# A change to a kernel

A Trainium2 kernel in raw Bass. Each change is traced through the code before it is run; then its result is given, and at the end why.

## The inputs

From the reference program:

~~~python
D_MODEL = 2048
BATCH = 1
SEQ = 256
DEPTH = 2
N_MIXERS = 2
N_ATTN_LAYERS = (DEPTH + N_MIXERS - 1) // N_MIXERS
N_POOL_LAYERS = DEPTH // N_MIXERS
HEAD_DIM = 64
N_HEADS = D_MODEL // HEAD_DIM
N_KV_HEADS = N_HEADS // 8
GQA_GROUP = N_HEADS // N_KV_HEADS
WINDOW = 128
BLOCK = WINDOW
N_BUCKETS = 32
MAX_DISTANCE = 128
POOL_WINDOWS = (2, 4, 8, 16)
N_POOL_GROUPS = len(POOL_WINDOWS)
POOL_GROUP_DIM = D_MODEL // N_POOL_GROUPS
D_FF = 5632
CONV_WIDTH = 3
EPS = 1e-6
NEG_INF = -1e30
kernel_name = "hybrid_swa_sink_pool_convffn"
_drawn_inputs = setup_inputs
def setup_inputs(seed: int = 0) -> dict:
    key = jax.random.key(seed)
    ks = jax.random.split(key, 16)
    f32 = jnp.float32
    qkv_out = (N_HEADS + 2 * N_KV_HEADS) * HEAD_DIM
    return {
        "x": jax.random.normal(ks[0], (BATCH, SEQ, D_MODEL), f32),
        "norm_mix": 1.0 + 0.05 * jax.random.normal(ks[1], (DEPTH, D_MODEL), f32),
        "norm_ffn": 1.0 + 0.05 * jax.random.normal(ks[2], (DEPTH, D_MODEL), f32),
        "rel_bias": 0.5 * jax.random.normal(ks[3], (N_HEADS, N_BUCKETS), f32),
        "attn_w_qkv": jax.random.normal(ks[4], (N_ATTN_LAYERS, D_MODEL, qkv_out), f32) * D_MODEL ** -0.5,
        "attn_q_gain": 1.0 + 0.05 * jax.random.normal(ks[5], (N_ATTN_LAYERS, HEAD_DIM), f32),
        "attn_k_gain": 1.0 + 0.05 * jax.random.normal(ks[6], (N_ATTN_LAYERS, HEAD_DIM), f32),
        "attn_sinks": 0.5 * jax.random.normal(ks[7], (N_ATTN_LAYERS, N_HEADS), f32),
        "attn_w_o": jax.random.normal(ks[8], (N_ATTN_LAYERS, N_HEADS * HEAD_DIM, D_MODEL), f32) * (N_HEADS * HEAD_DIM) ** -0.5,
        "pool_w": jax.random.normal(ks[9], (N_POOL_LAYERS, N_POOL_GROUPS, POOL_GROUP_DIM, POOL_GROUP_DIM), f32) * POOL_GROUP_DIM ** -0.5,
        "pool_scale": 1.0 + 0.05 * jax.random.normal(ks[10], (N_POOL_LAYERS, D_MODEL), f32),
        "ffn_w_up": jax.random.normal(ks[11], (DEPTH, D_MODEL, 2 * D_FF), f32) * D_MODEL ** -0.5,
        "ffn_conv_w": jax.random.normal(ks[12], (DEPTH, CONV_WIDTH, 2 * D_FF), f32) * CONV_WIDTH ** -0.5,
        "ffn_conv_b": 0.02 * jax.random.normal(ks[13], (DEPTH, 2 * D_FF), f32),
        "ffn_w_down": jax.random.normal(ks[14], (DEPTH, D_FF, D_MODEL), f32) * D_FF ** -0.5,
    }
def setup_inputs(seed=0):
    import zlib
    import numpy as np
    out = dict(_drawn_inputs(seed))
    spreads = {}
    factors = {'attn_q_gain': 4.557, 'attn_k_gain': 4.439, 'attn_sinks': 26.7, 'ffn_conv_b': 3.003}
    for name, (base, spread) in spreads.items():
        noise = np.random.default_rng([zlib.crc32(name.encode()), seed]).standard_normal(out[name].shape)
        drawn = base * np.exp(spread * noise) if base else spread * noise
        out[name] = __import__('jax').numpy.asarray(drawn.astype(out[name].dtype))
    for name, factor in factors.items():
        out[name] = (out[name] * factor).astype(out[name].dtype)
    return out
~~~

## The kernel

This version passes the check below. Parts that the changes do not touch are left out, as marked.

~~~python
from contextlib import ExitStack
import concourse.bass as bass
from concourse import mybir
F32 = mybir.dt.float32
F32R = mybir.dt.float32r
I32 = mybir.dt.int32
ALU = mybir.AluOpType
ACT = mybir.ActivationFunctionType
AX = mybir.AxisListType
ds = bass.ds
P = 128
SLOTS = 4
UNIT_K = 4
UNIT_N = 512
# ... lines 15 to 17 left out
RSQRT_STEPS = 12
# ... lines 19 to 22 left out
def build_trunk(nc, x_in, norm_mix, norm_ffn, rel_bias, w_qkv, q_gain, k_gain, sinks, w_o, w_pool,
                pool_scale, w_up, conv_w, conv_b, w_down, bucket_onehot, pool_maps, out):
    T, D = x_in.shape[1], x_in.shape[2]
    DH = q_gain.shape[1]
    NH = sinks.shape[1]
    NB = rel_bias.shape[1]
    NKV = (w_qkv.shape[2] // DH - NH) // 2
    F = w_down.shape[1]
    KC = D // P
    FC = F // P
    TT = T // P
    DG = D // UNIT_N
    FG = F // UNIT_N
    PART = KC // UNIT_K
    WHOLE_PARTS = FG // PART
    LAST_PART = FG - WHOLE_PARTS * PART
    assert (T, TT, DG, NKV, KC, LAST_PART) == (256, 2, 4, 4, 16, 3) and NH == 8 * NKV and NH == NB == 32 and 2 * DH == P
    TURN_KV, TURN_Q0, TURN_WO = 0, 1, 1 + NKV
    TURN_FFN = [TURN_WO + DG, 0]
    PART_TURNS = 2 * PART + DG
    FFN_TURNS = WHOLE_PARTS * PART_TURNS + 2 * LAST_PART + DG * LAST_PART // UNIT_K
# ... lines 44 to 55 left out
    STEP_CHUNKS = [0, 8, 11, 14, KC]
    LAST_STEP_CHUNKS = [0, 6, 8, 10, KC - 4]
    PARTS = [PART] * WHOLE_PARTS + [LAST_PART]
    FIRST_UNITS = [(half, kq) for kq in range(UNIT_K) for half in range(2)]
# ... lines 60 to 74 left out
    def place(name, shape, dt=F32):
        n = 4
        for d in shape[1:]:
            n *= d
        t = nc.alloc_sbuf_tensor_at(name, [P] + list(shape[1:]), dt, offset=place_at[0])
        place_at[0] += (n + 31) // 32 * 32
        return t
    x_t = place("x_t", [P, KC, T])
    h_hl = place("h_hl", [P, KC, 2 * T], F32R)
    g_at = place_at[0]
    g_hl = place("g_hl", [P, KC, 2 * T], F32R)
    raw = place("raw", [P, SLOTS, UNIT_K, UNIT_N])
    w_hi = place("w_hi", [P, SLOTS, UNIT_K, UNIT_N], F32R)
    w_lo = place("w_lo", [P, SLOTS, UNIT_K, UNIT_N], F32R)
# ... lines 89 to 94 stand in the diff
    token_rstd = place("token_rstd", [P, TT])
    q_gain_col = place("q_gain_col", [P, 1])
    k_gain_col = place("k_gain_col", [P, 1])
# ... lines 98 to 100 left out
    x_rows = place("x_rows", [P, TT, D])
# ... lines 102 to 106 left out
    onehot = place("onehot", [P, P])
    bias_rows = place("bias_rows", [P, BIAS_ROW])
    taps_early = place("taps_early", [P, 2, 4, 2 * FC])
# ... lines 110 to 116 stand in the diff
    v_rows = place("v_rows", [P, TT, NKV, DH])
    v_group = place("v_group", [P, TT, 1, DH])
    o_rows = place("o_rows", [P, 4, DH])
    bias_b = place("bias_b", [P, 4, 2 * P])
# ... lines 121 to 126 stand in the diff
    sink_arg = place("sink_arg", [P, 2, 4])
    sink_exp = place("sink_exp", [P, 2, 4])
    row_den = place("row_den", [P, 2, 4])
    row_rinv = place("row_rinv", [P, 2, 4])
# ... lines 131 to 137 stand in the diff
    tail = place("tail", [P, 4, T])
    pre = place("pre", [P, 4, T])
    y_gate = place("y_gate", [P, 4, T])
# ... lines 141 to 151 left out
    with ExitStack() as ctx:
        ps = ctx.enter_context(nc.psum_tensor("ps", [P, 8, UNIT_N], F32))
        def sem(name):
            return ctx.enter_context(nc.semaphore(name))
        raw_landed = [sem(f"raw_landed{s}") for s in range(SLOTS)]
        hi_split, lo_split, units_done = sem("hi_split"), sem("lo_split"), sem("units_done")
        x_landed = [sem(f"x_landed{i}") for i in range(4)]
        params_landed, cols_landed, table_landed = sem("params_landed"), sem("cols_landed"), sem("table_landed")
        table_turned = sem("table_turned")
        ident_zero, ident_ready = sem("ident_zero"), sem("ident_ready")
        gains_landed, gains_turned, gains_ready = sem("gains_landed"), sem("gains_turned"), sem("gains_ready")
        params_turned, params_ready = sem("params_turned"), sem("params_ready")
        x_turned, x_copied = sem("x_turned"), sem("x_copied")
        bias_filled, bias_built, bias_stored = sem("bias_filled"), sem("bias_built"), sem("bias_stored")
        bias_landed = [sem("bias_landed_a"), sem("bias_landed_b")]
        ssq_done, rstd_ready, sink_ready = sem("ssq_done"), sem("rstd_ready"), sem("sink_ready")
# ... lines 168 to 176 stand in the diff
        probs_turned, probs_t_act, probs_t_dve = sem("probs_turned"), sem("probs_t_act"), sem("probs_t_dve")
        pv_done, o_ready, o_turned, o_hi, o_lo = sem("pv_done"), sem("o_ready"), sem("o_turned"), sem("o_hi"), sem("o_lo")
        tail_copied, banks_added = sem("tail_copied"), sem("banks_added")
        x_added = sem("x_added")
        squared, ssq_reduced, ssq_local_ready, ssq_all_ready, token_scale = sem("squared"), sem("ssq_reduced"), sem("ssq_local_ready"), sem("ssq_all_ready"), sem("token_scale")
        pre_scaled, tap_mid, tap_prev, conv_done = sem("pre_scaled"), sem("tap_mid"), sem("tap_prev"), sem("conv_done")
        silu_done, gated, g_hi, g_lo = sem("silu_done"), sem("gated"), sem("g_hi"), sem("g_lo")
        taps_landed = sem("taps_landed")
        pool_map_landed, z_ready, pooled = sem("pool_map_landed"), sem("z_ready"), sem("pooled")
        token_sums_turned, mixer_scale = sem("token_sums_turned"), sem("mixer_scale")
        out_turned, out_copied = sem("out_turned"), sem("out_copied")
        out_stored = [sem("out_stored_even"), sem("out_stored_odd")]
        block = ctx.enter_context(nc.Block())
        @block.sync
        def _(sp):
            sp.dma_start(gain_rows[0:2 * KC, :], norm_mix.rearrange("l (c p) -> (l c) p", p=P)).then_inc(gains_landed, 16)
            sp.dma_start(gain_rows[2 * KC:4 * KC, :], norm_ffn.rearrange("l (c p) -> (l c) p", p=P)).then_inc(gains_landed, 16)
            sp.dma_start(gain_rows[4 * KC:5 * KC, :], pool_scale[0].rearrange("(c p) -> c p", p=P)).then_inc(gains_landed, 16)
# ... lines 195 to 202 left out
            for kq in range(4):
                if kq + 1 < 4:
                    load_x(kq + 1)
                load(TURN_KV, kq, qkv_v[:, 4 * kq:4 * kq + 4, D:D + UNIT_N], first=True)
            with sp.Fori(0, NKV) as g:
                for kq in range(4):
                    load(TURN_Q0 + g, kq, qkv_v[:, 4 * kq:4 * kq + 4, ds(g * UNIT_N, UNIT_N)])
            with sp.Fori(0, DG) as j:
                for kq in range(4):
                    load(TURN_WO + j, kq, wo_v[:, 4 * kq:4 * kq + 4, ds(j * UNIT_N, UNIT_N)])
            def load_up(layer, turn, f):
                for half in range(2):
                    for kq in range(4):
                        load(turn + half, kq, up_v[layer][:, 4 * kq:4 * kq + 4, ds(f * UNIT_N + half * F, UNIT_N)])
            for layer in range(2):
                for part, size in enumerate(PARTS):
                    turn = part_start(layer, part)[0]
                    if (layer, part) == (1, 0):
                        for n, (half, kq) in enumerate(FIRST_UNITS):
                            load(turn + n // SLOTS, n % SLOTS, up_v[layer][:, 4 * kq:4 * kq + 4, half * F:half * F + UNIT_N])
                        for half in range(2):
                            for kq in range(4):
                                load(turn + 2 + half, kq, up_v[layer][:, 4 * kq:4 * kq + 4, UNIT_N + half * F:2 * UNIT_N + half * F])
                    with sp.Fori(first_in_loop(layer, part), size) as i:
                        load_up(layer, i * 2 + turn, i + part * PART)
                    if part < WHOLE_PARTS:
                        with sp.Fori(0, DG) as j:
                            for kq in range(4):
                                load(j + (turn + 2 * PART), kq,
                                     down_v[layer][:, part * KC + 4 * kq:part * KC + 4 * kq + 4, ds(j * UNIT_N, UNIT_N)])
                    else:
                        for n, (j, kq) in enumerate(LAST_UNITS):
                            k = part * KC + 4 * kq
                            load(turn + 2 * size + n // SLOTS, n % SLOTS, down_v[layer][:, k:k + 4, j * UNIT_N:(j + 1) * UNIT_N])
# ... lines 237 to 239 left out
            for j in range(DG):
                sp.wait_ge(out_copied, j + 1)
                sp.dma_start(out_v[:, :, j * UNIT_N:(j + 1) * UNIT_N],
                             (y_gate if j % 2 == 0 else y_val)[:].rearrange("p a t -> p (a t)").rearrange(
                                 "p (t d) -> p t d", t=TT)).then_inc(out_stored[j % 2], 16)
            for b in range(2):
                sp.wait_ge(out_stored[b], 16 * (DG // 2))
        @block.gpsimd
        def _(pool):
            nc.gpsimd.memset(ident[:], 0.0).then_inc(ident_zero, 1)
            nc.gpsimd.memset(mirror[:], 0.0).then_inc(ident_zero, 1)
            nc.gpsimd.memset(ones[:], 1.0).then_inc(ident_zero, 1)
            pool.wait_ge(ident_zero, 3)
            nc.gpsimd.affine_select(out=ident[:], in_=ident[:], compare_op=ALU.not_equal, fill=1.0, base=0,
                                    pattern=[[-1, P]], channel_multiplier=1).then_inc(ident_ready, 1)
            nc.gpsimd.affine_select(out=mirror[:], in_=mirror[:], compare_op=ALU.not_equal, fill=1.0, base=1 - P,
                                    pattern=[[1, P]], channel_multiplier=1).then_inc(ident_ready, 1)
            for l in range(2):
                pool.dma_start(conv_rows[0:2 * FC, l, 0:3, :], conv_w[l].rearrange("k (c p) -> c k p", p=P)).then_inc(params_landed, 16)
# ... lines 259 to 261 left out
            for r in range(2):
                pool.dma_start(q_gain_col[r * DH:(r + 1) * DH, :], q_gain.rearrange("a d -> d a"), allow_slow_non_contiguous=True).then_inc(cols_landed, 16)
                pool.dma_start(k_gain_col[r * DH:(r + 1) * DH, :], k_gain.rearrange("a d -> d a"), allow_slow_non_contiguous=True).then_inc(cols_landed, 16)
            pool.dma_start(sink[:], sinks.broadcast_to([P, NH])).then_inc(cols_landed, 16)
# ... lines 266 to 270 left out
            def load_bias(g, half):
                src = bass.AP(tensor=bias_rows_dram, offset=(g * 8 + 4 * half) * BIAS_ROW,
                              ap=[[1, P], [BIAS_ROW, 4], [1, 2 * P]])
                pool.dma_start(bias_ab[half][:], src).then_inc(bias_landed[half], 16)
            for half in range(2):
                if half == 1:
                    pool.wait_ge(k_rows_ready, TT)
                load_bias(0, half)
            with pool.Fori(1, NKV) as g:
# ... lines 280 to 282 left out
            pool.wait_ge(biased, 4 * NKV)
            pool.wait_ge(banks_added, 1)
            pool.dma_start(taps[:].rearrange("p l k c -> p (l k c)"), taps_dram.ap()[:, :]).then_inc(taps_landed, 16)
            for layer in range(2):
                if layer == 1:
                    pool.wait_ge(units_done, SLOTS * part_start(0, WHOLE_PARTS)[0])
                    pool.dma_start(pool_map[:].rearrange("p g t -> p (g t)"), pool_maps).then_inc(pool_map_landed, 16)
                pool.wait_ge(ssq_local_ready, (DG - 1) * (1 if layer == 0 else 3))
                if layer == 1:
                    pool.wait_ge(token_scale, RSQRT_STEPS)
                nc.gpsimd.partition_all_reduce(ssq_all[:], ssq_local[:], P, bass.bass_isa.ReduceOp.add).then_inc(ssq_all_ready, 1)
        @block.scalar
        def _(act):
# ... lines 296 to 301 left out
            def split_hi(turn, slot, first=False):
                act.wait_ge(raw_landed[slot], 16 * (turn + 1))
                if not first:
                    act.wait_ge(units_done, SLOTS * turn + (slot + 1 - SLOTS))
                nc.scalar.copy(w_hi[:, slot], raw[:, slot]).then_inc(hi_split, 1)
            def write_h_hi(chunks, gain_at):
                for k in chunks:
                    last = nc.scalar.activation(h_hl[:, k, 0:T], x_t[:, k, :], ACT.Identity, scale=gains[:, gain_at + k:gain_at + k + 1])
# ... lines 310 to 317 left out
            for tt in range(TT):
                nc.scalar.activation(g_hl[:, 4 * tt:4 * tt + 4, :].rearrange("p c t -> p (c t)"), x_rows[:, tt, :], ACT.Square,
                                     accum_out=token_ssq[:, tt:tt + 1]).then_inc(ssq_done, 1)
            for s in range(SLOTS):
                split_hi(TURN_Q0, s)
            act.wait_ge(rstd_ready, RSQRT_STEPS)
            act.wait_ge(bias_stored, 32)
            act.wait_ge(units_done, SLOTS * TURN_Q0)
            for tt in range(TT):
                nc.scalar.activation(v_rows[:, tt].rearrange("p h d -> p (h d)"), ps[:, 2 + tt, NKV * DH:2 * NKV * DH],
# ... lines 328 to 345 stand in the diff
            for tt in range(TT):
                act.wait_ge(k_turned, tt + 1)
# ... lines 348 to 357 stand in the diff
                    b, lo = s % 2, P * (1 - s % 2)
                    act.wait_ge(neg_max_ready, 4 * g + (s + 1))
                    for j in range(4):
# ... lines 361 to 364 left out
                def turned_out(s):
                    half, tt = divmod(s, 2)
                    act.wait_ge(o_turned, 4 * g + (s + 1))
                    c0 = 4 * g + 2 * half
                    nc.scalar.copy(g_hl[:, ds(c0, 2) if not last else slice(c0, c0 + 2), tt * P:(tt + 1) * P],
                                   ps[:, 7, 0:2 * P].rearrange("p (c q) -> p c q", c=2)).then_inc(o_hi, 1)
# ... lines 371 to 377 stand in the diff
                    kb = 1 - s % 2
                    nc.scalar.copy(probs_t[:, kb], ps[:, 4 + kb, :].rearrange("p (h q) -> p h q", h=4)).then_inc(probs_t_act, 1)
                    if s < 3 and not last:
                        split_hi(turn + 1, s)
                    if s in (1, 2) and last:
                        split_hi(turn + 1, s - 1)
# ... lines 384 to 391 stand in the diff
                split_hi(turn + 1, 3)
            with act.Fori(0, NKV - 1) as g:
                attend(g, TURN_Q0 + 1 + g, False)
            attend(NKV - 1, TURN_WO, True)
            def square_x(group, n):
# ... lines 397 to 400 left out
                nc.scalar.activation(squares_for(n)[:], x_t[:, 4 * group:4 * group + 4, :], ACT.Square).then_inc(squared, 1)
            for j in range(DG):
# ... lines 403 to 407 left out
                write_h_hi(range(4 * j, 4 * j + 4), 2 * KC)
            def copy_tail(group, end_unit, banks):
                act.wait_ge(units_done, end_unit)
                act.wait_ge(banks_added, group)
                nc.scalar.copy(tail[:], ps[:, banks:banks + 4, T:2 * T]).then_inc(tail_copied, 1)
            def mlp_group(turn, group, it, chunk0, split=0):
# ... lines 414 to 424 left out
                nc.scalar.copy(g_hl[:, chunk0:chunk0 + 4, 0:T] if isinstance(chunk0, int) else g_hl[:, ds(chunk0, 4), 0:T], y_val[:]).then_inc(g_hi, 1)
# ... lines 426 to 438 left out
            for layer in range(2):
# ... lines 440 to 453 left out
                for n, (j, kq) in enumerate(LAST_UNITS):
# ... lines 455 to 463 left out
                    elif kq == LAST_PART - 1:
# ... lines 465 to 468 left out
                        if layer == 0:
                            act.wait_ge(x_added, X_LAST[0] + j + 1)
                            square_x(j, DG + j)
                            write_h_hi(range(4 * j, 4 * j + 4), KC)
                if layer == 0:
                    def finish(j):
                        act.wait_ge(x_added, X_POOL + j + 1)
                        write_h_hi(range(4 * j, 4 * j + 4), 3 * KC)
                    def scale_z(j):
                        act.wait_ge(units_done, SLOTS * TURN_POOL + j + 1)
                        for tt in range(TT):
                            last = nc.scalar.activation(z_rows[:, tt, j * UNIT_N:(j + 1) * UNIT_N], ps[:, 2 * j + tt, :],
                                                        ACT.Identity, scale=token_rstd[:, tt:tt + 1])
                        last.then_inc(z_ready, 1)
                    split_hi(TURN_POOL + 1, 0)
                    act.wait_ge(mixer_scale, RSQRT_STEPS)
# ... lines 485 to 501 left out
        def _(dve):
# ... lines 503 to 505 left out
            def write_h_lo(j, gain_at, n):
                dve.wait_ge(h_hi_ready, n + 1)
                for k in range(4 * j, 4 * j + 4):
                    last = nc.vector.scalar_tensor_tensor(h_hl[:, k, T:2 * T], x_t[:, k, :], gains[:, gain_at + k:gain_at + k + 1],
                                                          h_hl[:, k, 0:T].bitcast(F32), ALU.mult, ALU.subtract)
                last.then_inc(h_ready, 1)
            def mean_rsqrt(total, count, v, r, done, at):
                n = [0]
                def then(ins):
                    n[0] += 1
                    ins.then_inc(done, 1)
                    dve.wait_ge(done, at + n[0])
                mean, t = v
                then(nc.vector.tensor_scalar(mean, total, 1.0 / count, EPS, ALU.mult, ALU.add))
                then(nc.vector.tensor_scalar(t.bitcast(I32), mean.bitcast(I32), 1, None, ALU.arith_shift_right))
                then(nc.vector.tensor_scalar(r.bitcast(I32), t.bitcast(I32), -1.0, float(RSQRT_SEED), ALU.mult, ALU.add))
                for _ in range(3):
                    then(nc.vector.scalar_tensor_tensor(t, r, -0.5, r, ALU.mult, ALU.mult))
                    then(nc.vector.tensor_tensor(t, t, mean, ALU.mult))
# ... lines 525 to 530 stand in the diff
                for i in (2 * j, 2 * j + 1):
                    dve.wait_ge(x_turned, i + 1)
                    nc.vector.tensor_copy(x_t[:, 2 * i:2 * i + 2, :].rearrange("p c t -> p (c t)"), ps[:, X_BANKS[i], :]).then_inc(x_copied, 1)
# ... lines 534 to 547 left out
            nc.vector.tensor_scalar(q_gain_col[:], q_gain_col[:], DH ** -0.5, None, ALU.mult)
            nc.vector.tensor_scalar(neg_sink[:], sink[:], -1.0, None, ALU.mult).then_inc(sink_ready, 1)
            dve.wait_ge(ssq_done, TT)
            mean_rsqrt(token_ssq[:], D, (token_mean[:, 0], token_mean[:, 1]), token_rstd[:], rstd_ready, 0)
            split_lo(TURN_Q0, 0)
            split_lo(TURN_Q0, 1)
# ... lines 554 to 558 left out
            split_lo(TURN_Q0, 2)
            split_lo(TURN_Q0, 3)
            for tt in range(TT):
                dve.wait_ge(kv_squared, tt + 1)
                nc.vector.tensor_reduce(head_ssq[:, tt, 0:NKV], probs[:, tt, :].rearrange("p (h d) -> p h d", h=NKV), AX.X, ALU.add).then_inc(kv_summed, 1)
# ... lines 564 to 596 stand in the diff
                nc.vector.tensor_copy(v_group[:], v_rows[:, :, ds(g, 1) if not last else slice(g, g + 1), :]).then_inc(v_group_ready, 1)
                def bias_and_max(s):
                    half, tt = divmod(s, 2)
                    b, lo = s % 2, P * (1 - tt)
                    heads = (lambda t: t[:, ds(8 * g + 4 * half, 4)] if not last else t[:, 8 * g + 4 * half:8 * g + 4 * half + 4])
# ... lines 602 to 606 left out
                    for j in range(4):
                        i, o = divmod(j, 2)
                        h = 4 * half + 2 * o + i
                        last_op = nc.vector.scalar_tensor_tensor(probs[:, j, lo:], ps[:, 2 + i, 2 * P * o + lo:2 * P * (o + 1)],
                                                                 head_rinv[:, tt, h:h + 1], bias_ab[half][:, j, lo:], ALU.mult, ALU.add)
                    last_op.then_inc(biased, 1)
                    dve.wait_ge(biased, 4 * g + (s + 1))
                    nc.vector.tensor_reduce(row_max[:, b, :], probs[:, :, lo:], AX.X, ALU.max).then_inc(maxed, 1)
                    dve.wait_ge(maxed, 4 * g + (s + 1))
                    nc.vector.scalar_tensor_tensor(by_bank(neg_max[:, b, :]), by_bank(row_max[:, b, :]), -1.0,
                                                   heads(neg_sink).rearrange("p (o i) -> p i o", i=2), ALU.mult, ALU.min).then_inc(neg_max_ready, 1)
                    dve.wait_ge(neg_max_ready, 4 * g + (s + 1))
                    nc.vector.tensor_tensor(by_bank(sink_arg[:, b, :]), by_bank(neg_max[:, b, :]),
                                            heads(sink).rearrange("p (o i) -> p i o", i=2), ALU.add).then_inc(sink_arg_ready, 1)
                def denominators(s):
                    b = s % 2
                    dve.wait_ge(exp_done, 4 * g + (s + 1))
                    nc.vector.tensor_tensor(row_den[:, b, :], row_sum[:, b, :], sink_exp[:, b, :], ALU.add).then_inc(den_ready, 1)
                    dve.wait_ge(den_ready, 4 * g + (s + 1))
                    nc.vector.reciprocal(row_rinv[:, b, :], row_den[:, b, :]).then_inc(rinv_ready, 1)
                def normalise_out(s):
# ... lines 628 to 630 left out
                    nc.vector.tensor_tensor(o_rows[:].rearrange("p (o i) d -> p o i d", i=2),
                                            ps[:, 6, 0:4 * DH].rearrange("p (o i d) -> p o i d", o=2, i=2),
                                            row_rinv[:, b, :].rearrange("p (i o) -> p o i", i=2).unsqueeze(3).broadcast_to([P, 2, 2, DH]),
                                            ALU.mult).then_inc(o_ready, 1)
                def out_lo(s):
                    half, tt = divmod(s, 2)
                    c0 = 4 * g + 2 * half
                    chunks = ds(c0, 2) if not last else slice(c0, c0 + 2)
                    dve.wait_ge(o_hi, 4 * g + (s + 1))
                    nc.vector.tensor_tensor(g_hl[:, chunks, T + tt * P:T + (tt + 1) * P], ps[:, 7, 0:2 * P].rearrange("p (c q) -> p c q", c=2),
                                            g_hl[:, chunks, tt * P:(tt + 1) * P].bitcast(F32), ALU.subtract).then_inc(o_lo, 1)
                bias_and_max(0)
# ... lines 643 to 649 stand in the diff
                        dve.wait_ge(probs_turned, 4 * g + (s + 1))
                        nc.vector.tensor_copy(probs_t[:, 1], ps[:, 5, :].rearrange("p (h q) -> p h q", h=4)).then_inc(probs_t_dve, 1)
# ... lines 652 to 659 stand in the diff
                    if s in (1, 2) and last:
                        split_lo(turn + 1, s - 1)
                    if s < 3:
# ... lines 663 to 670 left out
            with dve.Fori(0, NKV - 1) as g:
                attend(g, TURN_Q0 + 1 + g, False)
            attend(NKV - 1, TURN_WO, True)
            def sum_squares(n):
# ... lines 675 to 681 left out
                nc.vector.tensor_reduce((ssq_part if n % DG else ssq_local)[:], squares_for(n)[:].rearrange("p c t -> p t c"), AX.X, ALU.add).then_inc(ssq_reduced, 1)
                if n % DG:
                    dve.wait_ge(ssq_reduced, n + 1)
                    nc.vector.tensor_tensor(ssq_local[:], ssq_local[:], ssq_part[:], ALU.add).then_inc(ssq_local_ready, 1)
            def token_rsqrt(n):
                dve.wait_ge(ssq_all_ready, n + 1)
                mean_rsqrt(ssq_all[:], D, (ssq_mean[:, 0], ssq_mean[:, 1]), rstd[:], token_scale, n * RSQRT_STEPS)
            for j in range(DG):
# ... lines 690 to 692 left out
                dve.wait_ge(units_done, SLOTS * (TURN_WO + j + 1))
                x_group = x_t[:, 4 * j:4 * j + 4, :].rearrange("p c t -> p (c t)")
                nc.vector.tensor_tensor(x_group, x_group, ps[:, 2 * j:2 * j + 2, :].rearrange("p b n -> p (b n)"), ALU.add).then_inc(banks_added, 1)
                dve.wait_ge(banks_added, j + 1)
                sum_squares(j)
                write_h_lo(j, 2 * KC, DG + j)
            token_rsqrt(0)
            dve.wait_ge(taps_landed, 16)
            def add_banks(layer, group, banks):
                dve.wait_ge(tail_copied, group + (1 - DG - layer))
                nc.vector.tensor_tensor(pre[:], ps[:, banks:banks + 4, 0:T], tail[:], ALU.add).then_inc(banks_added, 1)
                dve.wait_ge(banks_added, group + 1)
            def conv(layer, group, banks, n, y, chunk0, norm=None):
# ... lines 706 to 710 left out
                nc.vector.tensor_tensor(pre[:], pre[:], rstd[:].unsqueeze(1).broadcast_to([P, 4, T]), ALU.mult).then_inc(pre_scaled, 1)
                dve.wait_ge(pre_scaled, n + 1)
                def tap(k, c):
                    return taps[:, layer, k, ds(chunk0 + c, 1)]
                for c in range(4):
                    last = nc.vector.tensor_scalar(y[:, c, :], pre[:, c, :], tap(2, c), tap(3, c), ALU.mult, ALU.add)
# ... lines 717 to 725 left out
            def gate_values(it, chunks):
                dve.wait_ge(conv_done, 2 * it + 2)
                dve.wait_ge(silu_done, it + 1)
                nc.vector.tensor_tensor(y_val[:], y_val[:], y_gate[:], ALU.mult).then_inc(gated, 1)
# ... lines 730 to 749 left out
            def add_last_to_x(layer):
                dve.wait_ge(units_done, SLOTS * (TURN_FFN[layer] + FFN_TURNS))
                x_group = x_t[:, 4 * (DG - 1):4 * DG, :].rearrange("p c t -> p (c t)")
                nc.vector.tensor_tensor(x_group, x_group, ps[:, 4:6, :].rearrange("p b n -> p (b n)"), ALU.add).then_inc(banks_added, 1)
                dve.wait_ge(banks_added, GROUP_FFN[layer] + FFN_GROUPS)
            def add_to_x(layer, group, banks, chunks, x_steps):
                add_banks(layer, group, banks)
                x_group = x_t[:, chunks, :]
                nc.vector.tensor_tensor(x_group, x_group, pre[:], ALU.add).then_inc(x_added, 1)
# ... lines 759 to 812 left out
        def _(pe):
            pe.wait_ge(ident_ready, 2)
            pe.wait_ge(gains_landed, 16 * 3)
            nc.tensor.transpose(ps[:, 0, 0:5 * KC], gain_rows[0:5 * KC, :], ident[0:5 * KC, 0:5 * KC]).then_inc(gains_turned, 1)
# ... lines 817 to 837 left out
            def turn_x(j):
# ... lines 839 to 842 left out
                for tt in range(TT):
                    for c in range(4):
                        last = nc.tensor.transpose(ps[:, OUT_BANKS[j] + tt, c * P:(c + 1) * P], x_t[:, 4 * j + c, tt * P:(tt + 1) * P], ident[:])
                last.then_inc(out_turned, 1)
            def rows_chunk(turn, c, bank0):
                slot, k = divmod(c, UNIT_K)
                if k == 0:
                    pe.wait_ge(lo_split, SLOTS * turn + (slot + 1))
                for tt in range(TT):
                    a_hi, a_lo = h_hl[:, c, tt * P:(tt + 1) * P], h_hl[:, c, T + tt * P:T + (tt + 1) * P]
                    o = ps[:, bank0 + tt, :]
                    nc.tensor.matmul(o, a_hi, w_hi[:, slot, k, :], start=(c == 0), stop=False)
                    nc.tensor.matmul(o, a_hi, w_lo[:, slot, k, :], start=False, stop=False)
                    last = nc.tensor.matmul(o, a_lo, w_hi[:, slot, k, :], start=False, stop=(c == KC - 1))
                if k == UNIT_K - 1:
                    last.then_inc(units_done, 1)
            def rows_unit(turn, kq, bank0):
                for k in range(UNIT_K):
                    rows_chunk(turn, 4 * kq + k, bank0)
            def narrow_chunk(turn, slot, k, act_hl, chunk, bank0, first, ended):
                if k == 0:
                    pe.wait_ge(lo_split, SLOTS * turn + (slot + 1))
                for c in range(4):
                    o = ps[:, bank0 + c // 2, (c % 2) * T:(c % 2 + 1) * T]
                    hi, lo = w_hi[:, slot, k, c * P:(c + 1) * P], w_lo[:, slot, k, c * P:(c + 1) * P]
                    clears = first and c % 2 == 0
                    nc.tensor.matmul(o, hi, act_hl[:, chunk, 0:T], start=clears, stop=False, skip_group_check=True)
                    nc.tensor.matmul(o, hi, act_hl[:, chunk, T:2 * T], start=False, stop=False, skip_group_check=True)
                    last = nc.tensor.matmul(o, lo, act_hl[:, chunk, 0:T], start=False, stop=ended, skip_group_check=True)
                if k == UNIT_K - 1:
                    last.then_inc(units_done, 1)
            def wo_chunk(turn, c, bank0):
                narrow_chunk(turn, c // UNIT_K, c % UNIT_K, g_hl, c, bank0, c == 0, c == KC - 1)
            def unit(turn, slot, act_hl, chunk0, banks, first, ended):
# ... lines 877 to 888 left out
                last.then_inc(units_done, 1)
            turn_in(0)
            turn_in(1)
            for kq in range(4):
                if kq < 2:
                    turn_in(kq + 2)
# ... lines 895 to 923 stand in the diff
                    r, i, o = DH * (a % 2), a % 2, a // 2
                    out_cols = slice(2 * P * o + P * (1 - tt), 2 * P * (o + 1))
                    last = nc.tensor.matmul(ps[:, 2 + i, out_cols], q_t[r:r + DH, 2 * half + o, tt * P:(tt + 1) * P],
                                            k_group[r:r + DH, 0, 0:P * (tt + 1)], start=True, stop=True)
                last.then_inc(scores_done, 1)
            def attend(g, turn, run_chunk, last_group):
                def turn_probs(s):
# ... lines 931 to 935 left out
                    for kb in range(1 - s % 2, 2):
                        for j in range(4):
                            last = nc.tensor.transpose(ps[:, 4 + kb, j * P:(j + 1) * P], probs[:, j, kb * P:(kb + 1) * P], ident[:])
                    last.then_inc(probs_turned, 1)
                def values(s):
# ... lines 941 to 946 left out
                    for a in range(4):
                        j = (a % 2) * 2 + a // 2
                        for kb in range(1 - tt, 2):
                            last = nc.tensor.matmul(ps[:, 6, a * DH:(a + 1) * DH], probs_t[:, kb, j, :],
                                                    v_group[:, kb if tt else 0, 0, :], start=(kb == 1 - tt), stop=(kb == 1))
                    last.then_inc(pv_done, 1)
                def turn_out(s):
# ... lines 954 to 956 left out
                    for c in range(2):
                        last = nc.tensor.matmul(ps[:, 7, c * P:(c + 1) * P],
                                                o_rows[:, 2 * c:2 * c + 2, :].rearrange("p a d -> p (a d)"), mirror[:], start=True, stop=True)
                    last.then_inc(o_turned, 1)
                steps = LAST_STEP_CHUNKS if last_group else STEP_CHUNKS
                for s in range(4):
# ... lines 963 to 966 left out
                    turn_probs(s)
                    if s < 3:
# ... lines 969 to 995 stand in the diff
            attend(NKV - 1, TURN_WO, first_wo_chunk, True)
            for j in range(1, DG):
                for c in range(KC):
                    wo_chunk(TURN_WO + j, c, 2 * j)
            def mlp_group(turn, group, h_steps):
                for half in range(2):
                    pe.wait_ge(banks_added, group + (half - 1))
                    for kq in range(4):
                        pe.wait_ge(h_ready, h_steps + kq + 1)
                        unit(turn + half, kq, h_hl, 4 * kq, 4 * half, kq == 0, kq == 3)
            def first_mlp_group(turn, group, h_steps):
                for n, (half, kq) in enumerate(FIRST_UNITS):
# ... lines 1008 to 1010 left out
                    unit(turn + n // SLOTS, n % SLOTS, h_hl, 4 * kq, 4 * half, kq == 0, kq == 3)
            for layer in range(2):
# ... lines 1013 to 1028 left out
                for n, (j, kq) in enumerate(LAST_UNITS):
# ... lines 1030 to 1034 left out
                    if j == DG - 1:
                        for k in range(UNIT_K):
                            narrow_chunk(turn + n // SLOTS, n % SLOTS, k, g_hl, 4 * kq + k, 4,
                                         kq == 0 and k == 0, kq == LAST_PART - 1 and k == UNIT_K - 1)
# ... lines 1039 to 1045 left out
                if layer == 0:
                    def pool_tokens(j):
                        pe.wait_ge(z_ready, j + 1)
                        for c in range(4):
                            o, f = ps[:, 2 * j + c // 2, :], slice(j * UNIT_N + c * P, j * UNIT_N + (c + 1) * P)
# ... lines 1051 to 1056 left out
                    for j in range(DG):
# ... lines 1058 to 1068 left out
                        last.then_inc(units_done, 1)
# ... lines 1070 to 1113 left out
~~~

## The check

Each version is built for the chip and then run in the instruction-level simulator with its race detector on. The run must end, and the outputs must be finite and agree with the reference within bounds. A version can fail by a data race, a semaphore race, a deadlock, NaN or inf, wrong values, a read of memory that it has not written, or a refusal by the build. The simulator fills memory that was never written with NaN and refuses most reads of bytes that still belong to an earlier tile.

## Change 1, to the kernel above

~~~diff
--- before.py
+++ after.py
@@ -89,6 +89,7 @@
     ident = place("ident", [P, P])
     mirror = place("mirror", [P, P])
     ones = place("ones", [P, 1])
+    half_ones = place("half_ones", [P, 2])
     gains = place("gains", [P, 5 * KC])
     token_ssq = place("token_ssq", [P, TT])
     token_mean = place("token_mean", [P, 2, TT])
@@ -110,7 +111,7 @@
     place_at[0] = stage_at
     probs = place("probs", [P, 4, 2 * P])
     probs_t = place("probs_t", [P, 2, 4, P])
-    q_rows = place("q_rows", [P, TT, UNIT_N])
+    k_rows = place("k_rows", [P, TT, UNIT_N])
     q_t = place("q_t", [P, 4, T])
     k_t = place("k_t", [P, NKV, T])
     k_group = place("k_group", [P, 1, T])
@@ -121,6 +122,7 @@
     head_ssq = place("head_ssq", [P, TT, 8])
     head_mean = place("head_mean", [P, 2, TT, 8])
     head_rinv = place("head_rinv", [P, TT, 8])
+    rstd_reversed = place("rstd_reversed", [P, 2, TT])
     row_max = place("row_max", [P, 2, 4])
     neg_max = place("neg_max", [P, 2, 4])
     row_sum = place("row_sum", [P, 2, 4])
@@ -131,7 +133,7 @@
     assert place_at[0] <= nc.sbuf_usable_end, (place_at[0], nc.sbuf_usable_end)
     bias_a = nc.alloc_sbuf_tensor_at("bias_a", [P, 4, 2 * P], F32, offset=g_at + (KC - 2) * 2 * T * 4)
     bias_ab = [bias_a, bias_b]
-    q_squares = nc.alloc_sbuf_tensor_at("q_squares", [P, TT, UNIT_N], F32, offset=g_at + (KC - 4) * 2 * T * 4)
+    q_squares = nc.alloc_sbuf_tensor_at("q_squares", [P, 4, T], F32, offset=g_at + (KC - 4) * 2 * T * 4)
     z_rows = nc.alloc_sbuf_tensor_at("z_rows", [P, TT, D], F32, offset=g_at)
     pool_map = nc.alloc_sbuf_tensor_at("pool_map", [P, DG, MAP_COLS], F32, offset=g_at + LAST_PART * UNIT_K * 2 * T * 4)
     place_at[0] = stage_at
@@ -168,9 +170,10 @@
         h_hi_ready, h_ready = sem("h_hi_ready"), sem("h_ready")
         kv_squared, kv_summed, kv_rinv, k_rows_ready = sem("kv_squared"), sem("kv_summed"), sem("kv_rinv"), sem("k_rows_ready")
         k_turned, k_t_ready = sem("k_turned"), sem("k_t_ready")
-        q_copied_act, q_copied_dve = sem("q_copied_act"), sem("q_copied_dve")
-        q_squared, q_summed, q_sums_turned, q_rinv = sem("q_squared"), sem("q_summed"), sem("q_sums_turned"), sem("q_rinv")
-        q_turned, q_t_act, q_t_dve = sem("q_turned"), sem("q_t_act"), sem("q_t_dve")
+        half_ones_ready = sem("half_ones_ready")
+        rstd_turned, rstd_copied = sem("rstd_turned"), sem("rstd_copied")
+        q_squared, q_t_ready, q_summed = sem("q_squared"), sem("q_t_ready"), sem("q_summed")
+        q_sums_scaled, q_rinv, q_scale_ready = sem("q_sums_scaled"), sem("q_rinv"), sem("q_scale_ready")
         k_group_ready, v_group_ready = sem("k_group_ready"), sem("v_group_ready")
         scores_done, biased, maxed, neg_max_ready = sem("scores_done"), sem("biased"), sem("maxed"), sem("neg_max_ready")
         sink_arg_ready, exp_done, den_ready, rinv_ready = sem("sink_arg_ready"), sem("exp_done"), sem("den_ready"), sem("rinv_ready")
@@ -328,18 +331,13 @@
                                      ACT.Identity, scale=token_rstd[:, tt:tt + 1])
                 nc.scalar.activation(probs[:, tt, :], ps[:, 2 + tt, 0:NKV * DH], ACT.Square,
                                      scale=token_rstd[:, tt:tt + 1]).then_inc(kv_squared, 1)
-            def copy_q(g, turn):
-                act.wait_ge(units_done, SLOTS * turn + SLOTS)
-                nc.scalar.activation(q_rows[:, 0, :], ps[:, 0, :], ACT.Identity, scale=token_rstd[:, 0:1]).then_inc(q_copied_act, 1)
-            def square_q(g):
-                nc.scalar.activation(q_squares[:, 0, :], ps[:, 0, :], ACT.Square, scale=token_rstd[:, 0:1])
-                act.wait_ge(q_copied_dve, g + 1)
-                nc.scalar.activation(q_squares[:, 1, :], ps[:, 1, :], ACT.Square, scale=token_rstd[:, 1:2]).then_inc(q_squared, 1)
-            def turned_q(g, group):
+            def reverse_tiles(t):
+                return t.rearrange("p (r q) -> p r q", q=P)[:, :, ::-1]
+            def square_q(g, b):
+                nc.scalar.activation(reverse_tiles(q_squares[:, 2 * b:2 * b + 2, :].rearrange("p c t -> p (c t)")),
+                                     ps[:, b, :].rearrange("p (r q) -> p r q", q=P), ACT.Square).then_inc(q_squared, 1)
+            def take_k(group):
                 nc.scalar.copy(k_group[:], k_t[:, group, :]).then_inc(k_group_ready, 1)
-                act.wait_ge(q_turned, 2 * g + 1)
-                nc.scalar.activation(q_t[:, :, 0:P], ps[:, 2, :].rearrange("p (c q) -> p c q", c=4),
-                                     ACT.Identity, scale=q_gain_col[:, 0:1]).then_inc(q_t_act, 1)
             split_hi(TURN_Q0 + 1, 0)
             split_hi(TURN_Q0 + 1, 1)
             act.wait_ge(cols_landed, 16 * 5)
@@ -348,10 +346,12 @@
                 nc.scalar.activation(k_t[:, :, tt * P:(tt + 1) * P], ps[:, 4 + tt, :].rearrange("p (h q) -> p h q", h=NKV),
                                      ACT.Identity, scale=k_gain_col[:, 0:1]).then_inc(k_t_ready, 1)
             split_hi(TURN_Q0 + 1, 2)
-            copy_q(0, TURN_Q0)
-            square_q(0)
+            act.wait_ge(units_done, SLOTS * TURN_Q0 + SLOTS)
+            square_q(0, 0)
+            act.wait_ge(q_t_ready, 1)
+            square_q(0, 1)
             act.wait_ge(k_t_ready, TT)
-            turned_q(0, slice(0, 1))
+            take_k(slice(0, 1))
             split_hi(TURN_Q0 + 1, 3)
             def attend(g, turn, last):
                 def exps(s):
@@ -371,7 +371,8 @@
                 exps(0)
                 for s in range(4):
                     if s == 3 and not last:
-                        copy_q(g + 1, turn)
+                        act.wait_ge(units_done, SLOTS * turn + SLOTS)
+                        square_q(g + 1, 0)
                     if s:
                         turned_out(s - 1)
                     act.wait_ge(probs_turned, 4 * g + (s + 1))
@@ -384,8 +385,9 @@
                     if s < 3:
                         exps(s + 1)
                 if not last:
-                    square_q(g + 1)
-                    turned_q(g + 1, ds(g + 1, 1))
+                    act.wait_ge(q_t_ready, 2 * g + 3)
+                    square_q(g + 1, 1)
+                    take_k(ds(g + 1, 1))
                 turned_out(3)
                 if last:
                     split_hi(turn + 1, 2)
@@ -525,6 +527,9 @@
                     then(nc.vector.scalar_tensor_tensor(r, t, 1.5, r, ALU.add, ALU.mult))
                 assert n[0] == RSQRT_STEPS
             nc.vector.memset(bias_rows[0:NH, :], MASKED).then_inc(bias_filled, 1)
+            for r in range(2):
+                for c in range(2):
+                    nc.vector.memset(half_ones[r * DH:(r + 1) * DH, c:c + 1], 1.0 if r == c else 0.0).then_inc(half_ones_ready, 1)
             dve.wait_ge(gains_turned, 1)
             nc.vector.tensor_copy(gains[:], ps[:, 0, 0:5 * KC]).then_inc(gains_ready, 1)
             def copy_x(j):
@@ -564,33 +569,35 @@
             dve.wait_ge(kv_summed, TT)
             mean_rsqrt(head_ssq[:, :, 0:NKV], DH, (head_mean[:, 0, :, 0:NKV], head_mean[:, 1, :, 0:NKV]), head_rinv[:, :, 0:NKV], kv_rinv, 0)
             for tt in range(TT):
-                rows = q_rows[:, tt, :].rearrange("p (h r d) -> p r h d", h=NKV, r=2)
+                rows = k_rows[:, tt, :].rearrange("p (h r d) -> p r h d", h=NKV, r=2)
                 for r in range(2):
                     last = nc.vector.scalar_tensor_tensor(
                         rows[:, r], ps[:, 2 + tt, 0:NKV * DH].rearrange("p (h d) -> p h d", h=NKV), token_rstd[:, tt:tt + 1],
                         head_rinv[:, tt, 0:NKV].unsqueeze(2).broadcast_to([P, NKV, DH]), ALU.mult, ALU.mult)
                 last.then_inc(k_rows_ready, 1)
-            def copy_q(g, turn):
-                dve.wait_ge(units_done, SLOTS * turn + SLOTS)
-                nc.vector.tensor_scalar(q_rows[:, 1, :], ps[:, 1, :], token_rstd[:, 1:2], None, ALU.mult).then_inc(q_copied_dve, 1)
-            def turned_q(g):
-                dve.wait_ge(q_turned, 2 * g + 2)
-                nc.vector.tensor_scalar(q_t[:, :, P:T], ps[:, 3, :].rearrange("p (c q) -> p c q", c=4),
-                                        q_gain_col[:, 0:1], None, ALU.mult).then_inc(q_t_dve, 1)
-            def sum_q(g):
-                dve.wait_ge(q_squared, g + 1)
-                nc.vector.tensor_reduce(head_ssq[:].rearrange("p t h -> p (t h)"), q_squares[:].rearrange("p t (h d) -> p (t h) d", h=8),
-                                        AX.X, ALU.add).then_inc(q_summed, 1)
+            dve.wait_ge(rstd_turned, 1)
+            nc.vector.tensor_copy(rstd_reversed[:, 0], ps[:, 6, 0:TT]).then_inc(rstd_copied, 1)
+            dve.wait_ge(rstd_copied, 1)
+            nc.vector.tensor_tensor(rstd_reversed[:, 1], rstd_reversed[:, 0], rstd_reversed[:, 0], ALU.mult).then_inc(rstd_copied, 1)
+            def take_q(g, b):
+                nc.vector.tensor_scalar(q_t[:, 2 * b:2 * b + 2, :].rearrange("p c t -> p (c t)").rearrange("p (r q) -> p r q", q=P)[:, :, ::-1],
+                                        ps[:, b, :].rearrange("p (r q) -> p r q", q=P), q_gain_col[:, 0:1], None, ALU.mult).then_inc(q_t_ready, 1)
             def norm_q(g):
-                dve.wait_ge(q_sums_turned, g + 1)
-                mean_rsqrt(ps[:, 6, 0:8 * TT].rearrange("p (t h) -> p t h", t=TT), DH, (head_mean[:, 0], head_mean[:, 1]), head_rinv[:],
-                           q_rinv, g * RSQRT_STEPS)
+                dve.wait_ge(q_summed, g + 1)
+                nc.vector.tensor_tensor(head_ssq[:], ps[:, 6, 0:8 * TT].rearrange("p (t h) -> p t h", t=TT),
+                                        rstd_reversed[:, 1].unsqueeze(2).broadcast_to([P, TT, 8]), ALU.mult).then_inc(q_sums_scaled, 1)
+                dve.wait_ge(q_sums_scaled, g + 1)
+                mean_rsqrt(head_ssq[:], DH, (head_mean[:, 0], head_mean[:, 1]), head_rinv[:], q_rinv, g * RSQRT_STEPS)
+                nc.vector.tensor_tensor(head_rinv[:], head_rinv[:], rstd_reversed[:, 0].unsqueeze(2).broadcast_to([P, TT, 8]),
+                                        ALU.mult).then_inc(q_scale_ready, 1)
+                dve.wait_ge(q_scale_ready, g + 1)
             for s in range(SLOTS - 1):
                 split_lo(TURN_Q0 + 1, s)
-            dve.wait_ge(k_turned, TT)
-            copy_q(0, TURN_Q0)
-            turned_q(0)
-            sum_q(0)
+            dve.wait_ge(units_done, SLOTS * TURN_Q0 + SLOTS)
+            take_q(0, 1)
+            dve.wait_ge(q_squared, 1)
+            take_q(0, 0)
+            dve.wait_ge(rstd_copied, 2)
             norm_q(0)
             split_lo(TURN_Q0 + 1, SLOTS - 1)
             def attend(g, turn, last):
@@ -643,7 +650,8 @@
                 denominators(0)
                 for s in range(4):
                     if s == 3 and not last:
-                        copy_q(g + 1, turn)
+                        dve.wait_ge(units_done, SLOTS * turn + SLOTS)
+                        take_q(g + 1, 1)
                     if s:
                         out_lo(s - 1)
                     if s % 2:
@@ -652,8 +660,8 @@
                     if s < 3:
                         bias_and_max(s + 1)
                     elif not last:
-                        turned_q(g + 1)
-                        sum_q(g + 1)
+                        dve.wait_ge(q_squared, 2 * g + 3)
+                        take_q(g + 1, 0)
                     normalise_out(s)
                     if s < 3 and not last:
                         split_lo(turn + 1, s)
@@ -895,29 +903,30 @@
                 pe.wait_ge(h_ready, kq + 1)
                 rows_unit(TURN_KV, kq, 2)
             turn_params()
+            def q_products(turn, c):
+                narrow_chunk(turn, c // UNIT_K, c % UNIT_K, h_hl, c, 0, c == 0, c == KC - 1)
             for kq in range(4):
                 if kq == 3:
                     for tt in range(TT):
                         pe.wait_ge(k_rows_ready, tt + 1)
                         for h in range(NKV):
-                            last = nc.tensor.transpose(ps[:, 4 + tt, h * P:(h + 1) * P], q_rows[:, tt, h * P:(h + 1) * P], ident[:])
+                            last = nc.tensor.transpose(ps[:, 4 + tt, h * P:(h + 1) * P], k_rows[:, tt, h * P:(h + 1) * P], ident[:])
                         last.then_inc(k_turned, 1)
-                rows_unit(TURN_Q0, kq, 0)
-            def turn_q(g):
+                    nc.tensor.matmul(ps[:, 6, 0:TT], mirror[:], token_rstd[:], start=True, stop=True).then_inc(rstd_turned, 1)
+                for c in range(4 * kq, 4 * kq + 4):
+                    q_products(TURN_Q0, c)
+            def sum_q(g):
+                pe.wait_ge(q_squared, 2 * g + 2)
                 for tt in range(TT):
-                    pe.wait_ge(q_copied_act if tt == 0 else q_copied_dve, g + 1)
                     for c in range(4):
-                        last = nc.tensor.matmul(ps[:, 2 + tt, c * P:(c + 1) * P], q_rows[:, tt, c * P:(c + 1) * P], mirror[:], start=True, stop=True)
-                    last.then_inc(q_turned, 1)
-            def turn_q_sums(g):
-                pe.wait_ge(q_summed, g + 1)
-                nc.tensor.matmul(ps[:, 6, 0:8 * TT], mirror[:], head_ssq[:].rearrange("p t h -> p (t h)"), start=True, stop=True).then_inc(q_sums_turned, 1)
+                        last = nc.tensor.matmul(ps[:, 6, 8 * tt + 2 * c:8 * tt + 2 * c + 2], q_squares[:, c, tt * P:(tt + 1) * P],
+                                                half_ones[:], start=True, stop=True)
+                last.then_inc(q_summed, 1)
             def scores(g, s):
                 half, tt = divmod(s, 2)
                 if s == 0:
                     pe.wait_ge(k_group_ready, g + 1)
-                    pe.wait_ge(q_t_act, g + 1)
-                    pe.wait_ge(q_t_dve, g + 1)
+                    pe.wait_ge(q_t_ready, 2 * g + 2)
                 else:
                     pe.wait_ge(biased, 4 * g + s)
                 for a in range(4):
@@ -969,27 +978,28 @@
                         scores(g, s + 1)
                     elif not last_group:
                         pe.wait_ge(biased, 4 * g + 4)
-                        turn_q(g + 1)
                     values(s)
                 if not last_group:
                     scores(g + 1, 0)
                 turn_out(3)
                 if not last_group:
-                    turn_q_sums(g + 1)
+                    sum_q(g + 1)
                 if last_group:
                     pe.wait_ge(o_lo, 4 * g + 4)
                     for c in range(steps[4], KC):
                         run_chunk(turn, c)
             def q_chunk(turn, c):
                 if c == 0:
-                    pe.wait_ge(q_squared, turn - TURN_Q0)
-                rows_chunk(turn, c, 0)
+                    pe.wait_ge(q_squared, 2 * turn - 2 * TURN_Q0)
+                    pe.wait_ge(q_t_ready, 2 * turn - 2 * TURN_Q0)
+                q_products(turn, c)
             def first_wo_chunk(turn, c):
                 if c == 0:
-                    pe.wait_ge(q_squared, NKV)
+                    pe.wait_ge(q_squared, 2 * NKV)
+                    pe.wait_ge(q_t_ready, 2 * NKV)
                 wo_chunk(turn, c, 0)
-            turn_q(0)
-            turn_q_sums(0)
+            pe.wait_ge(half_ones_ready, 4)
+            sum_q(0)
             scores(0, 0)
             with pe.Fori(0, NKV - 1) as g:
                 attend(g, TURN_Q0 + 1 + g, q_chunk, False)
~~~

### Trace

1. The diff, in order.
- `half_ones` [P,2] is added; `q_rows` becomes `k_rows`; `rstd_reversed` [P,2,TT] is added; `q_squares` is reshaped to [P,4,T].
- Nine q semaphores are replaced by nine.
- ACT: `square_q(g, b)` reads bank b and writes reversed tiles; `take_k` copies `k_group`.
- DVE: four memsets; bank 6 to `rstd_reversed`; `take_q(g, b)`; a new `norm_q`; the `k_turned` wait goes.
- PE: Q products go through `narrow_chunk` (banks 0, 1); a mirror matmul of `token_rstd` to bank 6; `sum_q` to bank 6; new waits in `scores`, `q_chunk` and `first_wo_chunk`.

2. Space. `half_ones` takes 8 bytes and `rstd_reversed` 16, 32 each after rounding. `q_squares` is 4·256·4 = 4096 bytes, as was 2·512·4. Growth is 64 bytes; the total cannot be formed from the printed lines.

3. Layout of Q. `narrow_chunk` with bank0 = 0 puts feature chunk c at bank c//2, columns (c%2)·256. Bank b therefore holds chunks 2b and 2b+1, four tiles of 128 tokens. `take_q` writes `q_t[:, 2b:2b+2]` from exactly that, each tile reversed. The removed mirror matmul gave column q' the token 127−q', the same order. Clearing: `first and c % 2 == 0` gives start on chunks 0 and 2, one per bank; chunk 1 finds cleared bits and overwrites, as the Trainium skill's PSUM page describes for disjoint columns.

4. Are the norms right? `sum_q` uses `q_squares[:, c, tt*P:...]` as stationary operand and `half_ones` as moving, so column 8·tt+2c+r sums features 64r to 64r+63 of chunk c: head 2c+r, on reversed-token partitions. `mirror` times `token_rstd` gives 127−p, the same order. `norm_q` multiplies by rstd², adds EPS inside `mean_rsqrt`, then multiplies by rstd. Since `q_t` no longer carries `token_rstd`, `head_rinv` must, and does. `bias_and_max` uses h = 4·half+2·o+i against `q_t` chunk 2·half+o, row half i: head 2(2·half+o)+i. They match.

5. `half_ones` contents: rows 0–63 column 0 are 1 and column 1 are 0; rows 64–127 the reverse. All 256 values are written by four memsets, starts at partitions 0 and 64. PE waits `half_ones_ready` 4 before `sum_q(0)`.

6. Operands. A step of −1 in a free dimension sits inside [P,4,128]; the VectorE page lists step ±1 for a packed mode, so a negative step is a form that engine takes. For ScalarE's reversed output the Trainium skill does not say; an operand there is a start address and step/count pairs. Outputs are fp32 in SBUF, inputs are one PSUM tensor each. `norm_q` multiplies one PSUM tensor by one SBUF broadcast, so only one PSUM input appears. The fp32 matmuls have both operands fp32.

7. Do ACT and DVE meet on banks 0 and 1? ACT does b=0 while DVE does b=1. ACT then waits `q_t_ready` 1 before b=1; DVE waits `q_squared` 1 before b=0. In the loop for g=0: ACT waits 2·0+3 = 3, DVE `q_squared` 3; two increments each came from group 0, so 3 is the first half of group 1. For g=2 both wait 7, and the total after group 3 is 8. Crossed without overlap.

8. May PE overwrite the banks early? `attend(0)` runs turn TURN_Q0+1; `q_chunk` at c=0 waits both counts at 2. At turn TURN_Q0+3 both are 6, and `first_wo_chunk` waits 8. Both readers of both banks are covered.

9. `q_t` rewritten while scores read it? `take_q(g+1, 1)` runs on DVE at s=3 after `bias_and_max(3)`, which consumes the score banks of step 3; its printed lines need scores finished (the wait itself is in lines left out). Also, `units_done` ≥ 4·turn+4 comes from chunk 15, and PE matmuls complete in program order. Line 963's group holds the chunk placement, unseen; `scores(g, 3)` is issued at PE step 2 and chunks 14, 15 belong to step 3, so the order holds from the printed step bounds.

10. `q_squares` rewritten while `sum_q` reads? `square_q(g+1, 0)` waits a `units_done` from matmuls issued after `sum_q(g)`. It covers `g_hl` chunks 12, 13; the last group writes these after `o_turned` 13, later on PE than `sum_q(3)`. `bias_a` starts at chunk 14. No overlap.

11. Bank 6. The rstd matmul follows `k_rows_ready` 2, which DVE raises after `rstd_ready` finished, so `token_rstd` exists. DVE reads after `rstd_turned`. `sum_q(0)` waits `q_squared` 2, which needs `q_t_ready` 1, which DVE issues after its `rstd_copied` 1 wait; the read is over. Later `sum_q(g+1)` follows `turn_out(3)`, whose data is `normalise_out(3)`'s output; the deciding wait lies in lines 954 to 956. The next `values(0)` needs probabilities built from DVE work after `norm_q`. An earlier user of bank 6 may be `turn_params`; those lines are left out, and no printed line shows a reader still active.

12. The dropped `k_turned` wait on DVE guarded the rewriting of `q_rows` while PE turned K from it. `k_rows` gets no second writer in attention, so nothing needs it; ACT still waits `k_turned`.

13. Banks 2 and 3: `scores(0, 0)` writes them after PE passed `k_rows_ready` 2; DVE's reads ended there, and ACT's ended at `kv_squared`, consumed by DVE before. For `scores(g+1, 0)`, `biased` 4g+4 stays.

14. Is there a cycle? At s=3, PE does its chunks, turns probabilities, runs values, then `scores(g+1, 0)` waits `q_t_ready` 2g+4 and `k_group_ready` g+2. Of each other's reads of banks 0 and 1, DVE's b=0 waits for ACT's b=0, and ACT's b=1 waits for DVE's b=1; `take_k` follows. `turn_out(3)` comes after and its consumers sit after these on ACT. DVE then needs `q_summed` g+2, raised by PE after `turn_out(3)`; `normalise_out(3)` precedes that on DVE. At the start, DVE's `rstd_turned` wait needs PE at kq=3, fed by `lo_split` of TURN_Q0, already raised. No loop of waits. `k_group` rewriting stays behind `exps(3)`, which waits `neg_max_ready` 4g+4.

15. DVE read-after-write: `rstd_copied` 1 before squaring, 2 before `norm_q`; `q_sums_scaled` before `mean_rsqrt`; its steps wait one by one; `q_scale_ready` before use. Each carries a semaphore.

16. Forecast. No fault follows from the printed lines. The riskiest access is the crossed reading of banks 0 and 1 with PE refilling them; `pe.wait_ge(q_squared, 2 * turn - 2 * TURN_Q0)` and its twin on `q_t_ready` close it. What stays open is the reversed slice in the builder and the earlier user of bank 6. A pass is expected.

Verdict before the run: it passes the check (chance of passing: 82 in 100).

### Result

The version passed the check.

## Why change 1 passed

A near version failed with a data race:

~~~text
RaceCondition: Serialization hazard (Pool instruction with Q7 core 4 writing SBUF partitions 64-79 then Pool instruction with Q7 core 0 writing SBUF partitions 64-79): the earlier instruction is Pool instruction #7 and engine Pool is only synchronized with Pool instructions through #4 when the current instruction issues; two Q7 cores both reading, or both writing, the same 16 SBUF partitions at the same time can corrupt data and hang the Pool engine (seen on trn2 hardware). Make the Pool engine wait for the earlier instruction's completion before it issues the current one.
Earlier instruction:
[cut]
~~~

From that version to this one:

~~~diff
--- before.py
+++ after.py
@@ -171,4 +171,5 @@
         kv_squared, kv_summed, kv_rinv, k_rows_ready = sem("kv_squared"), sem("kv_summed"), sem("kv_rinv"), sem("k_rows_ready")
         k_turned, k_t_ready = sem("k_turned"), sem("k_t_ready")
+        half_ones_ready = sem("half_ones_ready")
         rstd_turned, rstd_copied = sem("rstd_turned"), sem("rstd_copied")
         q_squared, q_t_ready, q_summed = sem("q_squared"), sem("q_t_ready"), sem("q_summed")
@@ -252,8 +253,5 @@
             nc.gpsimd.memset(mirror[:], 0.0).then_inc(ident_zero, 1)
             nc.gpsimd.memset(ones[:], 1.0).then_inc(ident_zero, 1)
-            for r in range(2):
-                for c in range(2):
-                    nc.gpsimd.memset(half_ones[r * DH:(r + 1) * DH, c:c + 1], 1.0 if r == c else 0.0).then_inc(ident_zero, 1)
-            pool.wait_ge(ident_zero, 7)
+            pool.wait_ge(ident_zero, 3)
             nc.gpsimd.affine_select(out=ident[:], in_=ident[:], compare_op=ALU.not_equal, fill=1.0, base=0,
                                     pattern=[[-1, P]], channel_multiplier=1).then_inc(ident_ready, 1)
@@ -530,4 +528,7 @@
                 assert n[0] == RSQRT_STEPS
             nc.vector.memset(bias_rows[0:NH, :], MASKED).then_inc(bias_filled, 1)
+            for r in range(2):
+                for c in range(2):
+                    nc.vector.memset(half_ones[r * DH:(r + 1) * DH, c:c + 1], 1.0 if r == c else 0.0).then_inc(half_ones_ready, 1)
             dve.wait_ge(gains_turned, 1)
             nc.vector.tensor_copy(gains[:], ps[:, 0, 0:5 * KC]).then_inc(gains_ready, 1)
@@ -998,4 +999,5 @@
                     pe.wait_ge(q_t_ready, 2 * NKV)
                 wo_chunk(turn, c, 0)
+            pe.wait_ge(half_ones_ready, 4)
             sum_q(0)
             scores(0, 0)
~~~

The change adds `half_ones`, whose rows 64 to 127 get their own memsets here, starting at partition 64. The engine that issues them is where the version could most easily have broken.

The near version issued them on Pool, directly after the full-height memsets of `ident`, `mirror` and `ones`; `pool.wait_ge(ident_zero, 7)` came only after all seven. In a Pool compute instruction the cores count from the operand's start partition. A memset starting at 0 has core 4 write partitions 64-79; one on `half_ones[r * DH:(r + 1) * DH, c:c + 1]` with r = 1 has core 0 write them. The message names these two cores. The earlier is likely the `ones` memset and the later the first r = 1 memset. The message supplies the deciding rule. The Trainium skill's GPSIMD page adds that consecutive Pool instructions are no barrier between cores.

Here the four memsets are `nc.vector.memset`. The three remaining Pool memsets and both `affine_select` instructions start at 0, so core 4 keeps 64-79. PE's `pe.wait_ge(ident_ready, 2)` no longer covers the operand once Vector writes it: each memset increments `half_ones_ready`, and `pe.wait_ge(half_ones_ready, 4)` stands before `sum_q(0)`, its first reader. The simulator pass does not settle a chip run, which was not run.

The trace in hindsight. The forecast was right. Step 5 traced the operand: four memsets fill all 256 values, and PE waits `half_ones_ready` 4 before `sum_q(0)`. It noted starts at 0 and 64, and step 1 put the memsets on DVE, but neither step said that the engine matters, the point on which the near version failed.



Step 9 rested on the left-out placement of chunks and the unseen score wait. Step 11 rested on lines 954 to 956, on the left-out `turn_params`, and on the place of `norm_q(g+1)`, which is not printed; step 14 rests on that place too. The pass settles, for the builder and simulator, the reversed slices and the earlier user of bank 6.

To carry over. When a change adds a Pool compute instruction whose operand starts at a partition other than 0, check whether an unwaited earlier Pool instruction gives the same 16 partitions to another core. When such a write sits on another engine instead, check that its reader is ordered after every one of the writes.
